# Transformer block with gated recurrence, dilated attention and seven-product feed-forward

A Trainium2 kernel in Tile, and a series of changes to it. Each change is traced through the code, then its result is given.

The kernel runs one block over 1536 tokens: modulated norm, a gated recurrent branch, dilated attention, a gated merge, an output projection, a gated feed-forward and a final norm. In the projections, the recurrent gates and the feed-forward, float32 operands are split into a rounded high part and a remainder, and each product is three matmuls on `pe` accumulating in PSUM. The output projection runs as twelve `wo_tile` steps in `WORDER`, whose closures in `pend` and `side` scale, transpose and combine activations through slices of one SBUF tile, `flat`. The feed-forward then walks 308 entries of `order`, seven products for each of 44 values of p, with weights built ahead into a twelve-entry `ring` and gate results held in `TX` slices of the same `flat`. Read and write dependencies in code order become semaphore waits, and pool tags with a fixed number of slots limit how far ahead work runs.

## The inputs

The reference program's inputs, by name, type and shape:

~~~text
x_prompt: float32 [1, 1024, 1024]
x_sample: float32 [1, 512, 1024]
c_prompt: float32 [1, 1024]
c_sample: float32 [1, 1024]
w_ada: float32 [1, 1024, 6144]
b_ada: float32 [1, 6144]
norm1_g: float32 [1, 1024]
w_in: float32 [1, 1024, 8704]
conv_w: float32 [1, 4, 1024]
conv_b: float32 [1, 1024]
rg_wa: float32 [1, 2, 16, 64, 64]
rg_ba: float32 [1, 2, 16, 64]
rg_wx: float32 [1, 2, 16, 64, 64]
rg_bx: float32 [1, 2, 16, 64]
rg_lambda: float32 [1, 2, 1024]
w_br_rnn: float32 [1, 1024, 1024]
w_br_attn: float32 [1, 512, 1024]
w_out: float32 [1, 1024, 1024]
norm2_g: float32 [1, 1024]
w_ffn_in: float32 [1, 1024, 5632]
w_ffn_out: float32 [1, 2816, 1024]
final_g: float32 [1024]
~~~

## The kernel

This version passes the check below. Parts that the changes do not touch are left out, as marked.

~~~python
from collections import deque
from contextlib import ExitStack
import numpy as np
import concourse.bass as bass
import concourse.tile as tile
from concourse import mybir
from concourse._compat import with_exitstack
F32 = mybir.dt.float32
F32R = mybir.dt.float32r
BF16 = mybir.dt.bfloat16
AF = mybir.ActivationFunctionType
ALU = mybir.AluOpType
PSUM = bass.MemoryType.PSUM
P = 128
D = 1024
KD = 8
SEQS = ((0, 1024), (1024, 512))
T = 1536
NCH = 3
CH = 512
NT = 12
NFF = 22
HT = 384
EPS = 1e-6
DILS = (1, 4, 16)
BIG = 1e30
FILL, NR, NA = (2, 5), 3, 3
SHUF = list(range(8, 16)) + list(range(8)) + list(range(16, 32))
def att_plan(g):
# ... lines 30 to 36 left out
    for base, n in SEQS:
        L = n // d
# ... lines 39 to 61 left out
):
# ... lines 63 to 80 left out
    const = ctx.enter_context(tc.tile_pool(name="const", bufs=1))
    act1 = ctx.enter_context(tc.tile_pool(name="act1", bufs=6))
    wts = ctx.enter_context(tc.tile_pool(name="wts", bufs=2))
    tmp = ctx.enter_context(tc.tile_pool(name="tmp", bufs=2))
    psm = ctx.enter_context(tc.tile_pool(name="psm", bufs=4, space=PSUM))
    pss = ctx.enter_context(tc.tile_pool(name="pss", bufs=4, space=PSUM))
    def mmb():
        return psm.tile([P, CH], F32, tag="mm", name="mm")
    def sdb():
        return pss.tile([P, CH], F32, tag="sd", name="sd")
    idt = const.tile([P, P], F32, name="idt")
    vec = const.tile([P, 144], F32, name="vec")
    AB = const.tile([P, 4, 2, KD], F32, name="AB")
    mod = const.tile([P, 4, 2, KD], F32, name="mod")
    st = const.tile([P, 64], F32, name="st")
# ... lines 96 to 104 left out
    def drain():
        while side:
            side.popleft()()
    class Stream:
        def __init__(self, srcs, pool=wts, shape=(P, KD, P), raw="raw", hi="hi", lo="lo", rb=None):
            self.srcs, self.pool, self.shape = srcs, pool, list(shape)
            self.tags, self.rb = (raw, hi, lo), rb
            self.raws, self.parts = {}, {}
            self.nl = self.ns = 0
        def load(self, n):
            while self.nl < min(n, len(self.srcs)):
                t = self.pool.tile(self.shape, F32, tag=self.tags[0], bufs=self.rb, name="wraw")
                sp.dma_start(out=t, in_=self.srcs[self.nl])
                self.raws[self.nl] = t
                self.nl += 1
        def split(self, n, eng=v):
            self.load(n)
            while self.ns < min(n, len(self.srcs)):
                t = self.raws.pop(self.ns)
                hi = self.pool.tile(self.shape, F32R, tag=self.tags[1], name="whi")
                lo = self.pool.tile(self.shape, F32R, tag=self.tags[2], name="wlo")
                split(t, hi, lo, eng)
                self.parts[self.ns] = (hi, lo)
                self.ns += 1
        def get(self, i):
            self.load(i + 1)
            self.split(i + 1)
            return self.parts.pop(i)
        def ahead(self, i):
            self.load(i + 2)
            self.split(i + 2)
            self.load(i + 3)
    def split(t, hi, lo, eng=v):
        s.copy(out=hi, in_=t)
        eng.tensor_tensor(out=lo, in0=t, in1=hi.bitcast(F32), op=ALU.subtract)
# ... lines 140 to 148 left out
    def rstd(dst, ss, n):
        a = st[:, 32:32 + n]
        b = st[:, 40:40 + n]
        v.tensor_scalar(out=a, in0=ss, scalar1=1.0 / D, scalar2=EPS, op0=ALU.mult, op1=ALU.add)
        s.sqrt(out=b, in_=a)
        v.reciprocal(out=dst, in_=b)
        v.tensor_tensor(out=b, in0=dst, in1=dst, op=ALU.mult)
        v.tensor_tensor(out=b, in0=b, in1=a, op=ALU.mult)
        v.tensor_scalar(out=b, in0=b, scalar1=-0.5, scalar2=1.5, op0=ALU.mult, op1=ALU.add)
        v.tensor_tensor(out=dst, in0=dst, in1=b, op=ALU.mult)
# ... lines 159 to 161 left out
    WORDER = (0, 3, 1, 4, 2, 5, 6, 7, 8, 9, 10, 11)
# ... lines 163 to 175 left out
    p0 = p0s.enter_context(tc.tile_pool(reuse_waits="tile", name="p0", bufs=1))
    ct = p0.tile([P, KD, 2], F32, name="ct")
    cb = p0.tile([P, 2, D], F32, name="cb")
# ... lines 179 to 183 left out
    def loadx(t):
        a = p0.tile([P, D], F32, tag="x", bufs=8, name="xt")
        sp.dma_start(out=a, in_=x[t * P:(t + 1) * P, :])
        xt.append(a)
    def norm_sq(t):
        jk = tmp.tile([P, D], BF16, tag="t2", name="jk")
        s.activation(out=jk, in_=xt[t], func=AF.Square, accum_out=st[:, t:t + 1])
# ... lines 191 to 200 left out
    def ada_load(hf):
        b1[hf] = p0.tile([2, CH], F32, tag="b1", name="b1")
        sp.dma_start(out=b1[hf], in_=b_ada1[:, hf * CH:(hf + 1) * CH])
        for n in range(4):
            a = p0.tile([P, 2, CH], F32, tag="wc", bufs=3, name="wc")
            sp.dma_start(out=a, in_=w_ada1[hf, n].rearrange("p (k m) -> p k m", k=2))
            sc1[hf, n] = a
            a = p0.tile([P, D], F32, tag="ws", bufs=4, name="ws")
# ... lines 209 to 214 left out
    def ada_dve(n, q):
        jk = tmp.tile([P, D], BF16, tag="t2", name="jk")
        v.tensor_tensor_reduce(out=jk, in0=sh1[n], in1=cb[:, q, :], scale=1.0, scalar=0.0,
                               op0=ALU.mult, op1=ALU.add, accum_out=AB[:, 1, q, n:n + 1])
    def ada_bias(hf, q):
        kr = slice(4 * hf, 4 * hf + 4)
        v.tensor_tensor(out=AB[:, 1, q, kr], in0=AB[:, 1, q, kr], in1=vec[:, 104 + 4 * hf:108 + 4 * hf], op=ALU.add)
    def ada_done(hf):
        kr = slice(4 * hf, 4 * hf + 4)
        mr = p0.tile([2, CH], F32, tag="mr", name="mr")
# ... lines 225 to 231 left out
    def h_tiles():
        h.append(tuple(act1.tile([P, KD, CH], F32R, tag="a", name=nm) for nm in ("hh", "hl")))
# ... lines 234 to 238 left out
    def h_ev(cc, k, ps):
        hh, hl = h[cc]
        q = 0 if cc < 2 else 1
        tt = p0.tile([P, CH], F32, tag="ht", bufs=3, name="ht")
# ... lines 243 to 245 left out
    def h_range(cc, k0, k1):
        for k in range(k0, k1):
            h_ev(cc, k, h_tr(cc, k))
# ... lines 249 to 276 left out
    def zgroup(w, cc, xs=None, nk=KD):
# ... lines 278 to 280 left out
        W = (lambda k: hi[:, k], lambda k: lo[:, k])
        X = (lambda k: hh[:, k], lambda k: hl[:, k])
# ... lines 283 to 304 left out
        def end(cc, e):
            evacs[e](next(gs[cc][e]), cc)
# ... lines 307 to 349 left out
    def mg_evac(i):
        def f(ps, cc):
            t = tmp.tile([P, CH], F32, tag="t2", name="gs")
            s.activation(out=t, in_=ps, func=AF.Sigmoid)
            g_.dma_start(out=gated[i, :, cc * CH:(cc + 1) * CH], in_=t)
        return f
# ... lines 356 to 362 left out
    with ExitStack() as sc:
        pr = sc.enter_context(tc.tile_pool(reuse_waits="tile", name="pr", bufs=1))
        kk = pr.tile([P, 3, 2, KD], F32, name="kk")
        ta = pr.tile([P, 16], F32, name="ta")
        tb = pr.tile([P, 16], F32, name="tb")
        tu = pr.tile([P, 16], F32, name="tu")
# ... lines 369 to 386 left out
        def big(nm, dt=F32):
            return pr.tile([P, T], dt, tag="r", bufs=11, name=nm)
        def xr_evac(xp):
            def f(ps, cc):
                o = 2 + cc * CH if cc < 2 else 1028
                s.copy(out=xp[:, o:o + CH], in_=ps)
            return f
        def gr_evac(gg):
            def f(ps, cc):
                s.copy(out=gg[:, cc * CH:(cc + 1) * CH], in_=ps)
            return f
        gparts = []
        zero = tmp.tile([P, 4, P], F32, tag="t2", name="zero")
        v.memset(zero, 0.0)
        for i in range(1):
            gparts.append([pr.tile([P, 4, P], F32R, name=f"g{nm}{i}") for nm in ("hi", "lo")])
            for a in gparts[i]:
                v.tensor_copy(out=a, in_=zero)
        def gw_load(j):
            a = pr.tile([P, 4, 64], F32, tag="graw", bufs=2, name="graw")
# ... lines 407 to 412 left out
        def rnn_side(j, xp, gwp):
            R = {}
# ... lines 415 to 429 left out
                def f():
                    hi, lo = gwp
                    cols = slice(cc * CH, (cc + 1) * CH)
                    for a, nm in enumerate((f"r{dd}", f"i{dd}")):
                        q = 2 * dd + a
                        ps = sdb()
                        pe.matmul(ps, lhsT=hi[:, q], rhs=R["xh"][:, cols], start=True, stop=False)
                        pe.matmul(ps, lhsT=hi[:, q], rhs=R["xl"][:, cols], start=False, stop=False)
                        pe.matmul(ps, lhsT=lo[:, q], rhs=R["xh"][:, cols], start=False, stop=True)
                        s.activation(out=R[nm][:, cols], in_=ps, func=AF.Sigmoid,
                                     bias=vec[:, 56 + 8 * q + j:57 + 8 * q + j])
                return f
            def decay(dd):
                def f():
                    r, i = R[f"r{dd}"], R[f"i{dd}"]
                    a0 = R[f"a{dd}"] = big("a0")
                    s.activation(out=a0, in_=r, func=AF.Exp, scale=kk[:, 1, dd, j:j + 1])
                    s.activation(out=r, in_=r, func=AF.Tanh, scale=kk[:, 2, dd, j:j + 1])
                    g_.tensor_tensor(out=i, in0=i, in1=R["xc"], op=ALU.mult)
                    v.scalar_tensor_tensor(out=r, in0=a0, scalar=1.0, in1=r, op0=ALU.add, op1=ALU.mult)
                    v.tensor_scalar(out=a0, in0=r, scalar1=-1.0, scalar2=1.0, op0=ALU.mult, op1=ALU.add)
                    v.scalar_tensor_tensor(out=r, in0=a0, scalar=1.0, in1=r, op0=ALU.add, op1=ALU.mult)
                return f
            def roots():
                for dd in range(2):
                    s.sqrt(out=R[f"r{dd}"], in_=R[f"r{dd}"])
            def scan(dd):
                def f():
                    r, i, a0 = R[f"r{dd}"], R[f"i{dd}"], R[f"a{dd}"]
                    v.tensor_tensor(out=i, in0=i, in1=r, op=ALU.mult)
                    for b0, n in SEQS:
                        a_, u_, o_ = a0[:, b0:b0 + n], i[:, b0:b0 + n], r[:, b0:b0 + n]
                        if dd:
                            a_, u_, o_ = a_[:, ::-1], u_[:, ::-1], o_[:, ::-1]
                        v.tensor_tensor_scan(out=o_, data0=a_, data1=u_, initial=0.0, op0=ALU.mult, op1=ALU.add)
# ... lines 465 to 475 left out
        def nop():
            pass
        def seq(*fs):
            return lambda: [f() for f in fs]
        prev = None
        for j in range(KD + 1):
# ... lines 482 to 487 left out
            xp = pr.tile([P, T + 8], F32, tag="xp", name="xp")
# ... lines 489 to 505 left out
    with ExitStack() as sc:
        pa = sc.enter_context(tc.tile_pool(reuse_waits="tile", name="pa", bufs=2))
        rp = pa.tile([P, 2, T], F32, name="rp", bufs=1)
        mk = pa.tile([P, 512], F32, name="mk", bufs=1)
# ... lines 510 to 516 left out
        def unf(t, d):
            return t.rearrange("p (l r) -> p l r", r=d)
        def rope_evac(dst, d, scale):
            def f(ps, cc):
                t1 = pa.tile([P, CH], F32, tag="t1", name="t1")
                sh = pa.tile([P, CH], F32, tag="sh", name="sh")
                cols = slice(cc * CH, (cc + 1) * CH)
                v.scalar_tensor_tensor(out=t1, in0=ps, scalar=scale, in1=rp[:, 0, cols], op0=ALU.mult, op1=ALU.mult)
                v.stream_shuffle(sh, ps, SHUF)
                v.scalar_tensor_tensor(out=sh, in0=sh, scalar=scale, in1=rp[:, 1, cols], op0=ALU.mult, op1=ALU.mult)
                v.tensor_tensor(out=fold(dst, cc, d), in0=unf(t1, d), in1=unf(sh, d), op=ALU.add)
            return f
        def v_evac(dst, d):
            def f(ps, cc):
                s.copy(out=fold(dst, cc, d), in_=unf(ps, d))
            return f
        def att_side(g, j, qf, kf, vf, sg):
# ... lines 534 to 538 left out
            vt = pa.tile([P, 16, P], F32, tag="vt", name="vt")
            def vts(lo, hi):
                def f():
                    ps = sdb()
                    n0 = order[lo]
                    w = blocks[n0][1]
                    for n in range(lo, hi):
                        o, w = blocks[order[n]]
                        pe.transpose(ps[:w, (n - lo) * P:(n - lo + 1) * P], vf[:, o:o + w], idt)
                    s.copy(out=vt[:w, lo:hi, :], in_=ps[:w, :(hi - lo) * P].rearrange("p (n m) -> p n m", m=P))
# ... lines 549 to 553 left out
            S = {}
            def stA(i):
                def f():
                    ks, n, mc, use = tiles[i]
                    tt = i % 4
                    if tt == 0:
                        S["ot"] = pa.tile([P, 4, P], F32, tag="ot", name="ot")
                    ot = S["ot"]
                    ps = [sdb(), sdb()]
                    sm = pa.tile([P, 2, 256], F32, tag="sm", bufs=2, name="sm")
                    for e in range(2):
                        r = slice(64 * e, 64 * e + 64)
                        pe.matmul(ps[e][:, :n], lhsT=qf[r, P * i:P * i + P], rhs=kf[r, ks:ks + n],
                                  start=True, stop=True)
                    for e in range(2):
                        v.tensor_tensor_reduce(out=sm[:, e, :n], in0=ps[e][:, :n], in1=mk[:, mc:mc + n],
                                               scale=1.0, scalar=BIG, op0=ALU.add, op1=ALU.min,
                                               accum_out=sg[:, i, 4 * j + e:4 * j + e + 1])
                    for e in range(2):
                        s.activation(out=sm[:, e, :n], in_=sm[:, e, :n], func=AF.Exp, scale=-1.0,
                                     bias=sg[:, i, 4 * j + e:4 * j + e + 1], accum_out=sg[:, i, 4 * j + 2 + e:4 * j + 3 + e])
                    S[i] = sm, ot
                return f
            def stB(i):
                def f():
                    use = tiles[i][3]
                    sm, ot = S[i]
                    ps = sdb().rearrange("p (b e m) -> p b e m", b=2, e=2)
                    pt = pa.tile([P, 2, 2, P], F32, tag="pt", name="pt")
                    for b, (m, o, w) in enumerate(use):
                        for e in range(2):
                            pe.transpose(ps[:w, b, e, :], sm[:, e, o:o + w], idt)
                    if len(use) == 2 and use[0][2] == use[1][2]:
                        v.tensor_copy(out=pt, in_=ps)
                    else:
                        for b, (m, o, w) in enumerate(use):
                            v.tensor_copy(out=pt[:w, b], in_=ps[:w, b])
                    S[i] = pt, ot
                return f
            def stC(i):
                def f():
                    use = tiles[i][3]
                    pt, ot = S.pop(i)
                    tt = i % 4
                    if tt == 0:
                        S["o"] = sdb()
                    ps = S["o"]
                    for e in range(2):
                        for b, (m, o, w) in enumerate(use):
                            pe.matmul(ps[:, tt * P + 64 * e:tt * P + 64 * e + 64], lhsT=pt[:w, b, e, :],
                                      rhs=vt[:w, pos[m], 64 * e:64 * e + 64],
                                      start=(b == 0), stop=(b == len(use) - 1))
                    if tt == 3:
                        s.copy(out=ot, in_=ps.rearrange("p (t m) -> p t m", m=P))
                        r0 = (i - 3) * P
                        g_.dma_start(out=od[g][r0:r0 + 4 * P, j, :].rearrange("(t p) m -> p t m", p=P), in_=ot)
                        if i == NT - 1 and j == 3:
                            g_.dma_start(out=statd[g].rearrange("(t p) m -> p t m", p=P), in_=sg)
# ... lines 612 to 624 left out
        for g in range(3):
            sg = pa.tile([P, NT, 16], F32, tag="sg", bufs=2, name="sg")
            for j in range(4):
                qf = pa.tile([P, T], F32, tag="qk", bufs=4, name="qf")
                kf = pa.tile([P, T], F32, tag="qk", bufs=4, name="kf")
                vf = pa.tile([P, T], F32, tag="vf", bufs=1, name="vf")
# ... lines 631 to 638 left out
    act2 = a2.enter_context(tc.tile_pool(reuse_waits="tile", name="act2", bufs=4))
    def big2(nm, shape, dt=F32R):
        return act2.tile(shape, dt, tag="b", name=nm)
    att = []
    rnn = []
    def ada_slots(sl, first, last):
        def start():
# ... lines 646 to 648 left out
            load(8 * first + 1)
        def load(n):
            sp.dma_start(out=sl[:, 2 + n % 2, :], in_=w_ada2[8 + n])
        def ttr(n, q):
            def f():
                jk = tmp.tile([P, D], BF16, tag="t2", name="jk")
                v.tensor_tensor_reduce(out=jk, in0=sl[:, 2 + n % 2, :], in1=sl[:, q, :], scale=1.0, scalar=0.0,
                                       op0=ALU.mult, op1=ALU.add, accum_out=mod[:, n // 8, q, n % 8:n % 8 + 1])
                if q and n + 2 < 8 * last:
                    load(n + 2)
# ... lines 659 to 664 left out
    def gate_rows(i, m):
        ps = sdb()
        pe.transpose(ps[:16, :P], mod[:, m].rearrange("p a k -> p (a k)"), idt)
        gt = tmp.tile([16, P], F32, tag="t2", name="gt")
# ... lines 669 to 676 left out
    with ExitStack() as sc:
        pc = sc.enter_context(tc.tile_pool(reuse_waits="tile", name="pc", bufs=2))
        def comb():
            S = {}
            ring = big2("ring", [P, 4096], F32)
            def tok(a, g, t):
# ... lines 683 to 685 left out
                return src.rearrange("(r l) m -> l r m", r=d)[tt * n:(tt + 1) * n]
            def load(t):
                o3 = ring[:, (t % 2) * 1536:(t % 2 + 1) * 1536].rearrange("p (g m) -> p g m", g=3)
                for g in range(3):
                    sp.dma_start(out=o3[:, g], in_=tok(od[g].rearrange("t j m -> t (j m)"), g, t))
                S[t] = o3
            s3 = pc.tile([P, 3, NT, 16], F32, name="s3", bufs=1)
            w3 = pc.tile([P, 3, NT, 8], F32, name="w3", bufs=1)
            u3 = pc.tile([P, NT, 8], F32, name="u3", bufs=1)
            u4 = pc.tile([P, NT, 8], F32, name="u4", bufs=1)
# ... lines 696 to 715 left out
            def work(t):
                o3 = S[t]
                full = [P, 8, 64]
                for g in range(3):
                    o = o3[:, g].rearrange("p (h m) -> p h m", m=64)
                    w = w3[:, g, t].unsqueeze(2).to_broadcast(full)
                    (g_ if g == 0 else v).tensor_tensor(out=o, in0=o, in1=w, op=ALU.mult)
                af = ring[:, 3072 + (t % 2) * 512:3072 + (t % 2 + 1) * 512]
                a = af.rearrange("p (j m) -> p j m", j=4)
# ... lines 725 to 740 left out
            weights()
            load(0)
            load(1)
            side.extend([lambda: None] * 6)
            side.append(weights2)
            for i in range(NT + 2):
                def f(i=i):
                    if i >= 2:
                        tr(i - 2)
                    if i < NT:
                        work(i)
                        if i + 2 < NT:
                            load(i + 2)
                side.append(f)
        comb()
# ... lines 756 to 758 left out
    with ExitStack() as sc:
        def rnn_load(cc):
            rh = act1.tile([P, KD, CH], F32R, tag="a", name="rh")
            rl = act1.tile([P, KD, CH], F32R, tag="a", name="rl")
            rnn.append((rh, rl))
            def f(k):
                a = wts.tile([P, 2, CH], F32, tag="raw", name="rraw")
                sp.dma_start(out=a, in_=rnnd[k:k + 2, :, cc * CH:(cc + 1) * CH].rearrange("k p n -> p k n"))
                split(a, rh[:, k:k + 2], rl[:, k:k + 2])
            for k in range(0, KD, 2):
                side.append(lambda k=k: f(k))
# ... lines 770 to 772 left out
        pb = sc.enter_context(tc.tile_pool(reuse_waits="tile", name="pb", bufs=2))
# ... lines 774 to 776 left out
        def gload(n):
            if n < KD * NCH:
                j, cc = glist[n]
                r = []
                for e in range(2):
                    t = pb.tile([P, CH], F32, tag=f"g{e}", bufs=2, name="gt")
                    g_.dma_start(out=t, in_=gated[8 * e + j, :, cc * CH:(cc + 1) * CH])
                    r.append(t)
                gq.append(r)
        i0 = zi[0]
        wl = [zs.get(i0), zs.get(i0 + 1)]
        def last2():
            for cc in range(NCH):
                for n in range(2):
                    for ps in zgroup(wl[n], cc):
                        if ps is not None:
                            mg_evac(14 + n)(ps, cc)
                        yield
                    if cc == 2:
                        was.split(n + 1)
                        wbs.split(n + 1)
                        if n == 0:
                            wbs.load(2)
                rnn_load(cc)
                if cc == 1:
                    side.append(lambda: (was.load(1), wbs.load(1), gload(0), gload(1)))
                    side.append(lambda: was.load(2))
        drive(last2(), 1.5)
        def mgroup(wa, wb, j, cc):
            gr, ga = gq.popleft()
            for ps in zgroup(wa, cc, rnn[cc]):
                if ps is not None:
                    v.tensor_tensor(out=gr, in0=ps, in1=gr, op=ALU.mult)
                yield
            for ps in zgroup(wb, cc, (att[cc][:, 0], att[cc][:, 1]), 4):
                if ps is not None:
                    v.tensor_tensor(out=ga, in0=ps, in1=ga, op=ALU.mult)
                    t = tmp.tile([P, CH], F32, tag="t2", name="mo")
                    g_.tensor_tensor(out=t, in0=gr, in1=ga, op=ALU.add)
                    g_.dma_start(out=mergd[j, :, cc * CH:(cc + 1) * CH], in_=t)
                yield
        raws = deque()
        def wload(k):
            a = wts.tile([P, D], F32, tag="raw", name="woraw")
            sp.dma_start(out=a, in_=w_out[k])
            raws.append(a)
        def wo_load():
            def f(k):
                if k % 4 == 0:
                    wo.append(tuple(act1.tile([P, 4, D], F32R, tag="a", name=nm) for nm in ("woh", "wol")))
                hi, lo = wo[k // 4]
                split(raws.popleft(), hi[:, k % 4], lo[:, k % 4])
                if k == 1:
                    ms.split(1)
                if k + 2 < KD:
                    wload(k + 2)
            for k in range(KD):
                side.append(lambda k=k: f(k))
        def merge():
            ww = {}
            for n, (j, cc) in enumerate(glist):
                if cc == 0:
                    ww[j] = was.get(j), wbs.get(j)
                if n == len(glist) - 3:
                    while side:
                        side.popleft()()
                if cc == 2 and j % 2 == 0:
                    was.load(j + 4)
                    wbs.load(j + 3)
                yield from mgroup(*ww[j], j, cc)
                gload(n + 2)
                if cc == 2:
                    was.split(j + 3)
                    was.load(j + 4)
                    wbs.split(j + 3)
                    wbs.load(j + 4)
                if n == len(glist) - 5:
                    wload(0)
# ... lines 855 to 861 left out
    slot += [act1.tile([P, 4, D], F32R, tag="a", name="slot") for _ in range(2)]
    slot = [a.rearrange("p a b -> p (a b)") for a in slot]
    tops = ctx.enter_context(ExitStack())
    tp = tops.enter_context(tc.tile_pool(name="tp", bufs=1, reuse_waits="tile"))
    U = 4 * HT
    top = tp.tile([P, 10 * U], F32R, name="top")
    flat = tp.tile([P, 5632], F32, name="flat")
    def f32(a):
        return a.bitcast(F32)
    PROD = (
# ... lines 872 to 880 left out
    cslot += [slot[4][:, :2 * U], slot[5][:, :2 * U], slot[3][:, :2 * U]]
    def cparts(i):
        a = cslot[i].rearrange("p (a k n) -> p a k n", a=2, k=4)
        return a[:, 0], a[:, 1]
    place = [list(range(7)), [7] + list(range(6))]
    pend = []
    def combo(c, quads, cols):
        _, _, (a, b, op) = PROD[c]
        hi, lo = (x[:, :, cols] for x in cparts(place[0][c]))
        if b is None:
            s.copy(out=hi, in_=quads[a])
            v.tensor_tensor(out=lo, in0=quads[a], in1=f32(hi), op=ALU.subtract)
            return
        t = tmp.tile([P, 4, P], F32, tag="t2", name="sum")
        g_.tensor_tensor(out=t, in0=quads[a], in1=quads[b], op=op)
        s.copy(out=hi, in_=t)
        v.tensor_tensor(out=lo, in0=t, in1=f32(hi), op=ALU.subtract)
    raw = [flat[:, i:i + 1024].rearrange("p (k n) -> p k n", k=KD) for i in (4096, 0, 1024)]
    xins = [flat[:, 2048 + 1024 * i:2048 + 1024 * (i + 1)] for i in range(2)]
    gtt = f32(slot[4][:, 2 * U:])
    gts = []
    def wo_tile(n, t):
        q = 0 if t < 8 else 1
        if q not in gts:
            gts.append(q)
            sp.dma_start(out=gtt, in_=gtd[0, q:q + 1, :].partition_broadcast(P).rearrange("p a d -> p (a d)"))
        xin = xins[n % 2]
        sp.dma_start(out=xin, in_=x[t * P:(t + 1) * P, :])
        mh, ml = ms.get(n)
        pp = [mmb(), mmb()]
        for k in range(KD):
            wh, wl_ = wo[k // 4]
            kk_ = k % 4
            for (lt, w) in ((mh, wh), (mh, wl_), (ml, wh)):
                for e in range(2):
                    pe.matmul(pp[e], lhsT=lt[:, k], rhs=w[:, kk_, e * CH:(e + 1) * CH],
                              start=(k == 0 and lt is mh and w is wh), stop=(k == KD - 1 and lt is ml))
            if k == 1:
                ms.ahead(n)
            if k % 2:
                yield k
        for e in range(2):
            cols = slice(e * CH, (e + 1) * CH)
            v.tensor_tensor(out=pp[e], in0=pp[e], in1=gtt[:, cols], op=ALU.mult)
            v.tensor_tensor(out=xin[:, cols], in0=pp[e], in1=xin[:, cols], op=ALU.add)
            s.activation(out=pp[e], in_=xin[:, cols], func=AF.Square, accum_out=st[:, 2 * t + e:2 * t + e + 1])
        sp.dma_start(out=x1d[t * P:(t + 1) * P, :], in_=xin)
        v.tensor_tensor(out=st[:, 2 * t:2 * t + 1], in0=st[:, 2 * t:2 * t + 1], in1=st[:, 2 * t + 1:2 * t + 2],
                        op=ALU.add)
        rstd(st[:, 48 + n % 2:49 + n % 2], st[:, 2 * t:2 * t + 1], 1)
        def scale():
            v.tensor_scalar(out=xin, in0=xin, scalar1=st[:, 48 + n % 2:49 + n % 2], scalar2=None, op0=ALU.mult)
        def half(b):
            def f():
                ps = sdb()
                for m in range(4):
                    pe.transpose(ps[:, m * P:(m + 1) * P], xin[:, (4 * b + m) * P:(4 * b + m + 1) * P], idt)
                for m in range(4):
                    k = 4 * b + m
                    s.activation(out=raw[n % 3][:, k], in_=ps[:, m * P:(m + 1) * P], func=AF.Identity,
                                 scale=AB[:, 2, q, k:k + 1], bias=AB[:, 3, q, k:k + 1])
            return f
        def store():
            hf, o = divmod(t - 6, 3)
            g_.dma_start(out=h2d[hf, :, :, o * P:(o + 1) * P].rearrange("k p n -> p k n"), in_=raw[n % 3])
        pend[:] = [scale, half(0), half(1)]
        if t >= 6:
            pend.append(store)
        elif n % 2:
            r0, r1, i = raw[(n - 1) % 3], raw[n % 3], n // 2
            quads = {"11": r0[:, :4], "21": r0[:, 4:], "12": r1[:, :4], "22": r1[:, 4:]}
            pend.append(lambda: side.extend(
                [lambda c=c: combo(c, quads, slice(i * P, (i + 1) * P)) for c in (1, 0, 2, 3, 4, 5, 6)]))
    NP = 7 * 2 * NFF
    order = []
    for p in range(0, 2 * NFF, 2):
        if p in (NFF - 2, NFF):
            order += [(p + e, c) for c in range(7) for e in range(2)]
        else:
            order += [(p + e, c) for e in range(2) for c in range(7)]
    ffs = Stream([ffd[2 * n:2 * n + 2, :, cc * CH:(cc + 1) * CH].rearrange("k p n -> p k n")
                  for cc in range(NCH) for n in range(NFF // 2)], shape=(P, 2, CH))
    class Slots:
        def __init__(self):
            self.nl = self.ns = 0
            self.n = NCH * NFF // 2
            self.raw = None
        def at(self, i):
            a = slot[(3, 2, 1)[i % 3]].rearrange("p (a k n) -> p a k n", a=2, k=2)
            return a[:, 0], a[:, 1]
        def load(self, n):
            if self.raw is None:
                self.raw = act1.tile([P, 2, 2, D], F32, tag="a", name="foraw")
            while self.nl < min(n, self.n):
                kp = 2 * (self.nl % (NFF // 2))
                sp.dma_start(out=self.raw[:, self.nl % 2], in_=w_fo[kp:kp + 2].rearrange("k p n -> p k n"))
                self.nl += 1
        def split(self, n):
            while self.ns < min(n, self.n):
                hi, lo = self.at(self.ns)
                for k in range(2):
                    split(self.raw[:, self.ns % 2, k], hi[:, k], lo[:, k])
                self.ns += 1
        def get(self, i):
            self.load(i + 1)
            self.split(i + 1)
            return self.at(i)
        def ahead(self, i):
            self.load(i + 2)
            self.split(i + 2)
            self.load(i + 3)
    fos = Slots()
    wraws = {}
    ring = [slot[i][:, 1024 * e:1024 * (e + 1)] for i in range(3) for e in range(4)]
    def wraw(p):
        if p < 2 * NFF:
            for nm, e in (("g", 0), ("u", 1)):
                a = wts.tile([P, D], F32, tag=("raw", "hi", "lo")[p % 3], name="wf")
                sp.dma_start(out=a, in_=w_fi[2 * (p % NFF) + e])
                wraws[p, nm + "0"] = a[:, :CH]
                wraws[p, nm + "1"] = a[:, CH:]
    nsum, nbuilt, sums, late = [0], [0], {}, []
    def presum(upto):
        while nsum[0] < min(upto, NP):
            m = nsum[0]
            nsum[0] += 1
            p, c = order[m]
            _, (a, b, op), _ = PROD[c]
            sums[m] = wraws[p, a]
            if b is not None:
                sums[m] = tmp.tile([P, CH], F32, tag="t2", name="sum")
                g_.tensor_tensor(out=sums[m], in0=wraws[p, a], in1=wraws[p, b], op=op)
    def build(upto):
        presum(upto)
        while nbuilt[0] < min(upto, NP):
            m = nbuilt[0]
            nbuilt[0] += 1
            r = ring[m % 12]
            t = sums.pop(m)
            s.copy(out=r[:, :CH], in_=t)
            v.tensor_tensor(out=r[:, CH:], in0=t, in1=f32(r[:, :CH]), op=ALU.subtract)
            p, c = order[m]
            if c == 6:
                if p in (NFF - 2, NFF - 1):
                    late.append(p + 3)
                else:
                    wraw(p + 3)
    drain()
    for n, t in enumerate(WORDER):
        todo = list(pend)
        for k in wo_tile(n, t):
            for _ in range({1: 3, 3: 4}.get(k, 0)):
                if side:
                    side.popleft()()
            for f in {1: todo[:1], 3: [], 5: todo[1:2], 7: todo[2:]}[k]:
                f()
            if n == NT - 2 and k == 3:
                wraw(0)
            if n == NT - 1 and k == 3:
                build(7)
    wraw(1)
    wraw(2)
    with ExitStack() as sc:
        TX = [flat[:, o:o + HT] for a in (0, 2048, 4096, 4096 + 2 * HT) for o in (a, a + HT)]
        mix = [flat[:, o:o + 2 * HT].rearrange("p (k n) -> p k n", k=2) for o in (1024, 3072)]
        sec = [slot[i][:, 2 * U:2 * U + 2 * HT] for i in (3, 4, 5)]
        sec = [f32(a).rearrange("p (k n) -> p k n", k=2) for a in sec]
        halves = [(c, b) for c in range(7) if PROD[c][2][1] is not None for b in range(2)]
        H2 = [[h2d[j, 4 * i:4 * i + 4].rearrange("k p n -> p k n") for j in range(2)] for i in range(2)]
        def quad(nm):
            return H2[int(nm[0]) - 1][int(nm[1]) - 1]
        def sload(i):
            c, b = halves[i]
            for e in range(2):
                sp.dma_start(out=(sec[2], mix[1])[e] if i % 2 else sec[e],
                             in_=quad(PROD[c][2][e])[:, 2 * b:2 * b + 2])
        def ssum(i):
            c, b = halves[i]
            t0, t1 = (sec[2], mix[1]) if i % 2 else sec[:2]
            g_.tensor_tensor(out=mix[0], in0=t0, in1=t1, op=PROD[c][2][2])
            sp.dma_start(out=hsd[c, :, 2 * b:2 * b + 2], in_=mix[0])
        def pload(c):
            sp.dma_start(out=f32(cparts(place[1][c])[1]),
                         in_=hsd[c] if PROD[c][2][1] is not None else quad(PROD[c][2][0]))
        def pass1(c):
            hi, lo = cparts(place[1][c])
            for e in range(2):
                r = slice(2 * e, 2 * e + 2)
                t = f32(lo[:, r])
                s.copy(out=hi[:, r], in_=t)
                v.tensor_tensor(out=lo[:, r], in0=t, in1=f32(hi[:, r]), op=ALU.subtract)
        def product(m, ps):
            p, c = order[m]
            bh, bl = cparts(place[p // NFF][c])
            r = ring[m % 12]
            more = c > 3
            for k in range(4):
                kc = slice(k * P, (k + 1) * P)
                hi, lo = r[:, kc], r[:, CH + k * P:CH + (k + 1) * P]
                pe.matmul(ps, lhsT=hi, rhs=bh[:, k], start=k == 0 and not more, stop=False, skip_group_check=more)
                pe.matmul(ps, lhsT=hi, rhs=bl[:, k], start=False, stop=False, skip_group_check=more)
                pe.matmul(ps, lhsT=lo, rhs=bh[:, k], start=False, stop=k == 3, skip_group_check=more)
        todo = list(pend)
        banks = {}
        M1 = 7 * (NFF - 2)
        for m, (p, c) in enumerate(order):
            if c == 0:
                banks[p] = [a[:, :HT] for a in (mmb(), mmb(), sdb(), sdb())]
            P1, P2, P3, P4 = banks[p]
            X, Y, u2, r = TX[p % 2], TX[2 + p % 2], TX[4 + p % 2], TX[6 + p % 2]
            i, t0 = p % NFF, (p // NFF) * 2 * HT
            product(m, (P1, P2, P3, P4, P1, P2, P3)[c])
            if c == 0:
# ... lines 1094 to 1107 left out
                s.activation(out=u2, in_=P3, func=AF.Silu)
                v.tensor_tensor(out=X, in0=X, in1=P2, op=ALU.mult)
                sp.dma_start(out=ffd[i, :, t0:t0 + HT], in_=X)
                v.tensor_tensor(out=Y, in0=P3, in1=Y, op=ALU.add)
                v.tensor_tensor(out=Y, in0=Y, in1=u2, op=ALU.mult)
                sp.dma_start(out=ffd[i, :, t0 + HT:t0 + 2 * HT], in_=Y)
            if p == NFF - 1 and c < 6:
                pload(c + 1)
            if m == M1 + 6:
                for q in late:
                    wraw(q)
            build(min(m + 9, 7 + 2 * max(0, m - 3)) if m < M1 + 6 else max(M1 + 15, min(m + 9, 2 * m - M1 - 1)))
            if todo and m in (5, 10, 12, 14):
                todo.pop(0)()
            if 2 <= p <= 2 + len(halves) and c == 0:
                if p < 2 + len(halves):
                    sload(p - 2)
                if p > 2:
                    ssum(p - 3)
            if p == NFF - 4 and c == 0:
                pload(0)
            if p == NFF - 3 and c == 0:
                pass1(0)
            if 0 <= m - M1 - 5 <= 10 and (m - M1 - 5) % 2 == 0:
                pass1((m - M1 - 5) // 2 + 1)
            if p == 2 * NFF - 1 and c == 3:
                fos.load(1)
                ffs.load(1)
                fos.load(2)
                ffs.load(2)
            if p == 2 * NFF - 1 and c == 5:
                fos.split(1)
            if p == 2 * NFF - 1 and c == 6:
                ffs.split(1)
    tops.close()
    with ExitStack() as sc:
        po = sc.enter_context(tc.tile_pool(reuse_waits="tile", name="po", bufs=1))
        fgb = po.tile([P, D], F32, name="fgb")
        sp.dma_start(out=fgb, in_=final_g.partition_broadcast(P))
        gt2 = {}
        n = 0
        for cc in range(NCH):
            q = 0 if cc < 2 else 1
            if q not in gt2:
                gt2[q] = po.tile([P, D], F32, tag="gt", name="gt2")
                sp.dma_start(out=gt2[q], in_=gtd[1, q:q + 1, :].partition_broadcast(P).rearrange("p a d -> p (a d)"))
            pp = [[(mmb if t < 2 else sdb)() for e in range(2)] for t in range(4)]
            xin = [po.tile([P, D], F32, tag="xin", bufs=8, name="xo") for t in range(4)]
            xs = [po.tile([P, D], F32, tag="xs", bufs=8, name="xs") for t in range(4)]
            for t in range(4):
                g_.dma_start(out=xin[t], in_=x1d[(4 * cc + t) * P:(4 * cc + t + 1) * P, :])
            last = cc == NCH - 1
            NK = NFF // 2 - (2 if last else 0)
            def prod(t, kp, parts, es=(0, 1)):
                fh, fl, wh, wl_ = parts
                cols = slice(t * P, (t + 1) * P)
                for k2 in range(2):
                    k = 2 * kp + k2
                    for (lt, w) in ((fh, wh), (fh, wl_), (fl, wh)):
                        for e in es:
                            pe.matmul(pp[t][e], lhsT=lt[:, k2, cols], rhs=w[:, k2, e * CH:(e + 1) * CH],
                                      start=(k == 0 and lt is fh and w is wh), stop=(k == NFF - 1 and lt is fl))
            for kp in range(NK):
                parts = ffs.get(n) + fos.get(n)
                for t in range(4):
                    prod(t, kp, parts)
                    if t == 0:
                        ffs.ahead(n)
                        fos.ahead(n)
                n += 1
                if side:
# ... lines 1179 to 1183 left out
            def dest(t):
                return y_prompt[0, t * P:(t + 1) * P, :] if t < 8 else y_sample[0, (t - 8) * P:(t - 7) * P, :]
            def post(t, cc=cc, xin=xin, xs=xs):
                a = xin[t]
                for e in range(2):
                    cols = slice(e * CH, (e + 1) * CH)
# ... lines 1190 to 1194 left out
                for e in range(2):
                    cols = slice(e * CH, (e + 1) * CH)
                    v.scalar_tensor_tensor(out=a[:, cols], in0=a[:, cols], scalar=st[:, 20 + t:21 + t],
                                           in1=fgb[:, cols], op0=ALU.mult, op1=ALU.mult)
                    g_.dma_start(out=dest(4 * cc + t)[:, cols], in_=a[:, cols])
            def post_half(t, e):
                a, b = xin[t], xs[t]
                cols = slice(e * CH, (e + 1) * CH)
                v.tensor_tensor(out=b[:, cols], in0=pp[t][e], in1=gt2[q][:, cols], op=ALU.mult)
                v.tensor_tensor(out=a[:, cols], in0=a[:, cols], in1=b[:, cols], op=ALU.add)
                s.activation(out=pp[t][e], in_=a[:, cols], func=AF.Square,
                             accum_out=st[:, 8 * e + t:8 * e + t + 1])
                (v if e and t == 3 else g_).tensor_tensor(out=b[:, cols], in0=a[:, cols], in1=fgb[:, cols], op=ALU.mult)
            def post_last(t0, n):
                v.tensor_tensor(out=st[:, 16 + t0:16 + t0 + n], in0=st[:, t0:t0 + n], in1=st[:, 8 + t0:8 + t0 + n],
# ... lines 1210 to 1218 left out
            if last:
                parts = [ffs.get(n + i) + fos.get(n + i) for i in range(2)]
                for t in range(4):
                    for es in (((0, 1),) if t < 3 else ((0,), (1,))):
                        for i in range(2):
                            prod(t, NK + i, parts[i], es)
# ... lines 1225 to 1228 left out
                post_last(2, 2)
            else:
                for t in range(4):
                    scale(t)
                for t in range(4):
                    side.append(lambda t=t, f=post: f(t))
def tiled(w, m=P):
    k, n = w.shape
    return np.ascontiguousarray(w.reshape(k // P, P, n // m, m).transpose(2, 1, 0, 3)).reshape(n // m, P, (k // P) * m)
def cols(a):
    return np.ascontiguousarray(a.reshape(-1, KD, P).transpose(2, 0, 1)).reshape(P, -1)
def layouts(i):
# ... lines 1241 to 1261 left out
    fi = tiled(i["w_ffn_in"][0])
    o["w_fi"] = np.ascontiguousarray(np.stack([fi[:NFF], fi[NFF:]], 1)).reshape(2 * NFF, P, D)
    o["w_fo"] = i["w_ffn_out"][0].reshape(NFF, P, D)
    gw = np.stack([i["rg_wa"][0], i["rg_wx"][0]], 1).reshape(4, KD, 2, 64, 64)
    o["gw"] = np.ascontiguousarray(gw.transpose(1, 2, 3, 0, 4)).reshape(KD, P, 4, 64)
    o.update(constants())
    return o
def constants():
# ... lines 1270 to 1274 left out
    for e in (0, 64):
        for a in (0, 8):
            rope[e + a:e + a + 8, 0] = np.cos(ang)
            rope[e + a:e + a + 8, 1] = np.sin(ang) * (-1.0 if a == 0 else 1.0)
    mask = np.zeros((P, 512), np.float32)
    p, q = np.arange(P)[:, None], np.arange(256)[None, :]
# ... lines 1281 to 1285 left out
_INS = ["x", "cT", "c", "w_ada1", "w_ada2", "b_ada1", "vecs", "final_g", "w_in", "w_bra", "w_brb", "w_out", "w_fi",
        "w_fo", "gw", "rope", "mask", "ident"]
_OUTS = [((1, 1024, 1024), "float32"), ((1, 512, 1024), "float32")]
def kernel(**inputs):
# ... lines 1290 to 1294 left out
    for name in _INS:
        a = np.ascontiguousarray(host[name])
        arrays[f"in_{name}_dram"] = a
        args.append(nc.dram_tensor(f"in_{name}_dram", a.shape, mybir.dt.from_np(a.dtype), kind="ExternalInput").ap())
    for i, (shape, dtype) in enumerate(_OUTS):
        dt = mybir.dt.from_np(np.dtype(dtype))
        args.append(nc.dram_tensor(f"out_{i}_dram", shape, dt, kind="ExternalOutput").ap())
# ... lines 1302 to 1306 left out
~~~

## The check

Each version is built for the chip and then run in the instruction-level simulator with its race detector on. The run must end, and the outputs must be finite and agree with the reference within bounds. A version can fail by a data race (a PSUM bank conflict among them), a semaphore race, a deadlock, NaN or inf, wrong values, a read of memory that it has not written, or a refusal by the build. The simulator fills memory that was never written with NaN and refuses most reads of bytes that still belong to an earlier tile. Tile gives a tile its slot at its first write; tiles of one tag take their slots in the order in which the code first writes them, while other ready work may be reordered; a deadlock over slots is found when the kernel is built.

## Change 1, to the kernel above

~~~diff
--- before.py
+++ after.py
@@ -1019,21 +1019,17 @@
             t = sums.pop(m)
             s.copy(out=r[:, :CH], in_=t)
             v.tensor_tensor(out=r[:, CH:], in0=t, in1=f32(r[:, :CH]), op=ALU.subtract)
-            p, c = order[m]
-            if c == 6:
-                if p in (NFF - 2, NFF - 1):
-                    late.append(p + 3)
-                else:
-                    wraw(p + 3)
+            if order[m][1] == 6:
+                wraw(order[m][0] + 3)
     drain()
     for n, t in enumerate(WORDER):
         todo = list(pend)
         for k in wo_tile(n, t):
-            for _ in range({1: 3, 3: 4}.get(k, 0)):
+            for f in {1: todo[:1], 3: [], 5: todo[1:2], 7: todo[2:]}[k]:
+                f()
+            for _ in range(2):
                 if side:
                     side.popleft()()
-            for f in {1: todo[:1], 3: [], 5: todo[1:2], 7: todo[2:]}[k]:
-                f()
             if n == NT - 2 and k == 3:
                 wraw(0)
             if n == NT - 1 and k == 3:
~~~

The change makes `build` call `wraw` directly instead of through `late`, and runs `todo` before up to two `side` items at each step. Two things are to be checked: whether every `combo` reads its `raw` quads after both `half` calls fill them and before they are rewritten, and whether `wraw(23)` and `wraw(24)` reuse their `wts` slots only after the last `build` reading them.

`drain()` empties `side` before the loop, so inside it `side` holds only the seven `combo` calls of a pair. For odd n up to 5, tile n's `pend` runs in tile n+1: `scale` at k of 1, `half(0)` at 5, `half(1)` and the `side.extend` at 7. Two combos follow in that step, then two, two and one at k of 1, 3 and 5 of tile n+2. Their quads lie in `raw[(n - 1) % 3]` and `raw[n % 3]`. Tile n+2 fills the third buffer, and only tile n+3 rewrites the first. Every combo reads full, current quads.

In `order`, entry 152 is (20, 6) and entry 153 is (21, 6), each the last of its p. `wraw` stands after that entry's copy and subtract. `wraw(23)` takes tag "lo" as p of 20 did, and `wraw(24)` takes "raw" as p of 21 did, two tiles for two slots. They are called at m of 144 and 145; entry 155, the first of p 23, is built at m of 149. `late` is empty, so nothing loads twice.

Verdict: it passes the check.

Result: the version passed the check.

## Change 2, on top of change 1

~~~diff
--- before.py
+++ after.py
@@ -924,7 +924,7 @@
             v.tensor_tensor(out=pp[e], in0=pp[e], in1=gtt[:, cols], op=ALU.mult)
             v.tensor_tensor(out=xin[:, cols], in0=pp[e], in1=xin[:, cols], op=ALU.add)
             s.activation(out=pp[e], in_=xin[:, cols], func=AF.Square, accum_out=st[:, 2 * t + e:2 * t + e + 1])
-        sp.dma_start(out=x1d[t * P:(t + 1) * P, :], in_=xin)
+        g_.dma_start(out=x1d[t * P:(t + 1) * P, :], in_=xin)
         v.tensor_tensor(out=st[:, 2 * t:2 * t + 1], in0=st[:, 2 * t:2 * t + 1], in1=st[:, 2 * t + 1:2 * t + 2],
                         op=ALU.add)
         rstd(st[:, 48 + n % 2:49 + n % 2], st[:, 2 * t:2 * t + 1], 1)
@@ -999,7 +999,7 @@
                 sp.dma_start(out=a, in_=w_fi[2 * (p % NFF) + e])
                 wraws[p, nm + "0"] = a[:, :CH]
                 wraws[p, nm + "1"] = a[:, CH:]
-    nsum, nbuilt, sums, late = [0], [0], {}, []
+    nsum, nbuilt, sums = [0], [0], {}
     def presum(upto):
         while nsum[0] < min(upto, NP):
             m = nsum[0]
@@ -1055,11 +1055,9 @@
             t0, t1 = (sec[2], mix[1]) if i % 2 else sec[:2]
             g_.tensor_tensor(out=mix[0], in0=t0, in1=t1, op=PROD[c][2][2])
             sp.dma_start(out=hsd[c, :, 2 * b:2 * b + 2], in_=mix[0])
-        def pload(c):
-            sp.dma_start(out=f32(cparts(place[1][c])[1]),
-                         in_=hsd[c] if PROD[c][2][1] is not None else quad(PROD[c][2][0]))
         def pass1(c):
             hi, lo = cparts(place[1][c])
+            sp.dma_start(out=f32(lo), in_=hsd[c] if PROD[c][2][1] is not None else quad(PROD[c][2][0]))
             for e in range(2):
                 r = slice(2 * e, 2 * e + 2)
                 t = f32(lo[:, r])
@@ -1078,7 +1076,6 @@
                 pe.matmul(ps, lhsT=lo, rhs=bh[:, k], start=False, stop=k == 3, skip_group_check=more)
         todo = list(pend)
         banks = {}
-        M1 = 7 * (NFF - 2)
         for m, (p, c) in enumerate(order):
             if c == 0:
                 banks[p] = [a[:, :HT] for a in (mmb(), mmb(), sdb(), sdb())]
@@ -1107,34 +1104,23 @@
                 v.tensor_tensor(out=Y, in0=P3, in1=Y, op=ALU.add)
                 v.tensor_tensor(out=Y, in0=Y, in1=u2, op=ALU.mult)
                 sp.dma_start(out=ffd[i, :, t0 + HT:t0 + 2 * HT], in_=Y)
-            if p == NFF - 1 and c < 6:
-                pload(c + 1)
-            if m == M1 + 6:
-                for q in late:
-                    wraw(q)
-            build(min(m + 9, 7 + 2 * max(0, m - 3)) if m < M1 + 6 else max(M1 + 15, min(m + 9, 2 * m - M1 - 1)))
-            if todo and m in (5, 10, 12, 14):
+            build(m + 9)
+            if todo:
                 todo.pop(0)()
             if 2 <= p <= 2 + len(halves) and c == 0:
                 if p < 2 + len(halves):
                     sload(p - 2)
                 if p > 2:
                     ssum(p - 3)
-            if p == NFF - 4 and c == 0:
-                pload(0)
             if p == NFF - 3 and c == 0:
                 pass1(0)
-            if 0 <= m - M1 - 5 <= 10 and (m - M1 - 5) % 2 == 0:
-                pass1((m - M1 - 5) // 2 + 1)
+            if p == NFF - 1 and c < 6:
+                pass1(c + 1)
             if p == 2 * NFF - 1 and c == 3:
-                fos.load(1)
-                ffs.load(1)
                 fos.load(2)
                 ffs.load(2)
-            if p == 2 * NFF - 1 and c == 5:
-                fos.split(1)
-            if p == 2 * NFF - 1 and c == 6:
-                ffs.split(1)
+        fos.split(1)
+        ffs.split(1)
     tops.close()
     with ExitStack() as sc:
         po = sc.enter_context(tc.tile_pool(reuse_waits="tile", name="po", bufs=1))
~~~

The change moves the `x1d` store to `g_`, folds `pload` into `pass1`, removes `late`, and simplifies the timing of `build`, `todo` and the final loads and splits. Two things are to be checked: whether each `pass1` load follows the last first-half `product` reading its `cparts` slot, and whether every `build(m + 9)` finds its `wraws` loaded and its `ring` entry already consumed.

`place[0]` is 0 to 6 and `place[1]` is 7, then 0 to 5. `pass1(0)` at m of 133 loads slot 7, which the first-half products, using `place[0]`, never read. `pass1(c + 1)` runs at m of 141 + 2c and loads slot c. That slot's last first-half products are (20, c) at m of 140 + 2c and (21, c) in the same iteration, where `product` stands above the load. The load is a write after those reads, and (22, c + 1) needs it only at m of 156 + 2c. At most 14 `halves` exist, so `hsd` is complete by p of 16.

Step m builds up to entry m + 8. It lands in the `ring` place of entry m - 4, whose product was issued four steps before. `wraw(p + 3)` runs when (p, 6) is built. The tightest case is entry 152, which loads p 23 for entry 155; `wraw(1)` and `wraw(2)` precede the loop.

The last `raw[2]`, filled at m of 1 and 2, is columns 1024 to 2047 of `flat`. `TX` covers 0 to 767, 2048 to 2815 and 4096 to 5631, so they are disjoint.

Verdict: it passes the check.

Result: the version passed the check.

## Change 3, on top of change 2

~~~diff
--- before.py
+++ after.py
@@ -924,7 +924,7 @@
             v.tensor_tensor(out=pp[e], in0=pp[e], in1=gtt[:, cols], op=ALU.mult)
             v.tensor_tensor(out=xin[:, cols], in0=pp[e], in1=xin[:, cols], op=ALU.add)
             s.activation(out=pp[e], in_=xin[:, cols], func=AF.Square, accum_out=st[:, 2 * t + e:2 * t + e + 1])
-        g_.dma_start(out=x1d[t * P:(t + 1) * P, :], in_=xin)
+        sp.dma_start(out=x1d[t * P:(t + 1) * P, :], in_=xin)
         v.tensor_tensor(out=st[:, 2 * t:2 * t + 1], in0=st[:, 2 * t:2 * t + 1], in1=st[:, 2 * t + 1:2 * t + 2],
                         op=ALU.add)
         rstd(st[:, 48 + n % 2:49 + n % 2], st[:, 2 * t:2 * t + 1], 1)
@@ -1025,11 +1025,11 @@
     for n, t in enumerate(WORDER):
         todo = list(pend)
         for k in wo_tile(n, t):
+            for _ in range({1: 3, 3: 4}.get(k, 0)):
+                if side:
+                    side.popleft()()
             for f in {1: todo[:1], 3: [], 5: todo[1:2], 7: todo[2:]}[k]:
                 f()
-            for _ in range(2):
-                if side:
-                    side.popleft()()
             if n == NT - 2 and k == 3:
                 wraw(0)
             if n == NT - 1 and k == 3:
@@ -1105,7 +1105,7 @@
                 v.tensor_tensor(out=Y, in0=Y, in1=u2, op=ALU.mult)
                 sp.dma_start(out=ffd[i, :, t0 + HT:t0 + 2 * HT], in_=Y)
             build(m + 9)
-            if todo:
+            if todo and m > 3:
                 todo.pop(0)()
             if 2 <= p <= 2 + len(halves) and c == 0:
                 if p < 2 + len(halves):
~~~

The change returns the `x1d` store to `sp`, pops `side` three and four at a time before `todo`, and starts the final `todo` after `m` of 3. Two things are to be checked: whether the last `store` precedes every `sload` of its `h2d` columns, and whether the `sdb` tiles of the delayed `half` calls get slots alongside `banks[0]` and `banks[1]`.

`todo` after tile 11 is `scale`, `half(0)`, `half(1)`, `store`. With `m > 3` they run at m of 4, 5, 6 and 7. `store` writes `h2d[1]`, columns 256 to 383, from `g_`. The first `sload` stands at p of 2 and c of 0, which is m of 14, and no `pass1` stands before m of 133. All these `sp` loads follow the store in code, so they wait for its completion semaphore, the one order between DMAs that the Trainium skill's page on DMA grants. The store precedes every reader.

`pss` has four "sd" slots. First writes come as P3 and P4 of p 0 at m of 2 and 3, then `half(0)` and `half(1)` at 5 and 6: four tiles. P3 and P4 of p 1 follow at m of 9 and 10. Each `half` tile is given back after its four activations, which wait on no later product, so two slots return for them. P3 and P4 of p 0 have all their readers within p 0. No circle forms.

The `x1d` store on `sp` still stands before `scale`, which rewrites `xin` only after that read.

Verdict: it passes the check.

Result: the version passed the check.

## Change 4, on top of change 2

~~~diff
--- before.py
+++ after.py
@@ -1025,11 +1025,11 @@
     for n, t in enumerate(WORDER):
         todo = list(pend)
         for k in wo_tile(n, t):
+            for _ in range({1: 3, 3: 4}.get(k, 0)):
+                if side:
+                    side.popleft()()
             for f in {1: todo[:1], 3: [], 5: todo[1:2], 7: todo[2:]}[k]:
                 f()
-            for _ in range(2):
-                if side:
-                    side.popleft()()
             if n == NT - 2 and k == 3:
                 wraw(0)
             if n == NT - 1 and k == 3:
@@ -1105,7 +1105,7 @@
                 v.tensor_tensor(out=Y, in0=Y, in1=u2, op=ALU.mult)
                 sp.dma_start(out=ffd[i, :, t0 + HT:t0 + 2 * HT], in_=Y)
             build(m + 9)
-            if todo:
+            if todo and m > 3:
                 todo.pop(0)()
             if 2 <= p <= 2 + len(halves) and c == 0:
                 if p < 2 + len(halves):
~~~

The change pops `side` three and four at a time before `todo` in the `wo_tile` loop, and starts the final `todo` after `m` of 3. Two things are to be checked: whether the `sdb` tiles of the delayed `half` calls get slots alongside `banks[0]` and `banks[1]`, and whether the last tile's `xins[1]` and `raw[2]` stay intact in `flat` until their final reads.

`half` takes one `sdb` tile, and `pss` has four slots for tag "sd". With `m > 3` the closures run as `scale` at m of 4, `half(0)` at 5, `half(1)` at 6 and `store` at 7. P3 and P4 of `banks[0]` are first written at m of 2 and 3, so the four tiles fill the four slots in that order. `banks[1]` first writes P3 at m of 9 and P4 at m of 10. The two `half` tiles are free once their four activations each have read them, and those depend on the transposes of `xin`, on `AB` and on earlier reads of `raw`. The slots come back without any later product.

Tile 11 has n of 11, so it uses `xins[1]`, columns 3072 to 4095 of `flat`, and `raw[2]`, columns 1024 to 2047. `TX` covers 0 to 767, 2048 to 2815 and 4096 to 5631, disjoint from both. `mix[0]` starts at 1024 and `mix[1]` at 3072, but `ssum(0)` and `sload(1)` first write them at p of 3, m of 21. `half(1)` reads `xins[1]` at m of 6 and `store` reads `raw[2]` at m of 7, so both are intact.

Verdict: it passes the check.

Result: the version passed the check.

## Change 5, to the kernel above

~~~diff
--- before.py
+++ after.py
@@ -895,7 +895,7 @@
         g_.tensor_tensor(out=t, in0=quads[a], in1=quads[b], op=op)
         s.copy(out=hi, in_=t)
         v.tensor_tensor(out=lo, in0=t, in1=f32(hi), op=ALU.subtract)
-    raw = [flat[:, i:i + 1024].rearrange("p (k n) -> p k n", k=KD) for i in (4096, 0, 1024)]
+    raw = [flat[:, i:i + 1024].rearrange("p (k n) -> p k n", k=KD) for i in (0, 1024, 4096)]
     xins = [flat[:, 2048 + 1024 * i:2048 + 1024 * (i + 1)] for i in range(2)]
     gtt = f32(slot[4][:, 2 * U:])
     gts = []
~~~

The change reorders the three offsets into `flat` behind `raw` from 4096, 0, 1024 to 0, 1024, 4096. Two things are to be checked: whether the `raw` quads of each pair hold until its last `combo`, and whether the last tile's `raw[2]`, filled and stored at `m` of 10 to 14, shares no columns of `flat` with `TX` slices in use then.

`raw` covers the same three regions, 0 to 1023, 1024 to 2047 and 4096 to 5119, all clear of `xins` at 2048 to 4095. A pair ending at odd n fills two of them. Its seven combos run at k of 1 and 3 of tile n+2, where tile n+1's `half` calls write the third buffer, and a pair buffer is rewritten only in tile n+3. The first place holds.

Tile 11 uses `raw[11 % 3]`, now 4096 to 5119. `half(0)` fills 4096 to 4607 at m of 10, `half(1)` fills 4608 to 5119 at m of 12, and `store` reads all of it at m of 14. Between them p of 1, m of 7 to 13, finishes. Its `u2` is `TX[5]`, columns 4480 to 4863. `s.activation(out=u2, in_=P3, func=AF.Silu)` needs P3 with its second product, c of 6, so it runs at m of 13.

Dependency tracking keeps exactly this order: fill, Silu, store. So `store` sends Silu values in 384 of the 1024 columns, k of 3 to 5, into `h2d[1]` columns 256 to 383. The second-half products read them, and the outputs of token tile 11 are wrong.

Verdict: it gives wrong values.

Result: the version gave wrong values.

~~~text
output 0 (1, 1024, 1024): relative error 3.641e-06 (under 2e-2 is asked for); farthest at (0, 359, 808): 19.769895553588867 for 19.769451141357422
output 1 (1, 512, 1024): relative error 3.846e-01 (under 2e-2 is asked for); farthest at (0, 414, 699): 44.729007720947266 for -17.657846450805664
~~~
